# A change to a kernel

A Trainium2 kernel in raw Bass. Each change is traced through the code before it is run; then its result is given, and at the end why.

## The inputs

From the reference program:

~~~python
D_MODEL = 1024
BATCH = 1
SEQ = 512
DEPTH = 1
CHUNK = 64
Q_BLOCK = 128
D_CONV = D_MODEL // 2
CONV_WIDTH = 31
N_DIFF_HEADS = 4
DIFF_HEAD_DIM = 64
VALUE_HEAD_DIM = 2 * DIFF_HEAD_DIM
D_ATTN = N_DIFF_HEADS * VALUE_HEAD_DIM
D_IN = 2 * D_CONV + 3 * D_ATTN
REL_BUCKETS = 32
REL_MAX_DIST = 128
N_EXPERTS = 32
TOP_K = 4
D_FF = D_MODEL
SWIGLU_LIMIT = 7.0
SWIGLU_ALPHA = 1.702
MOE_BLOCK = 128
EPS = 1e-5
kernel_name = "hybrid_conv_diffattn_moe_block"
_drawn_inputs = setup_inputs
def setup_inputs(seed: int = 0) -> dict:
    key = jax.random.key(seed)
    ks = jax.random.split(key, 21)
    f32 = jnp.float32
    def nrm(k, shape, scale):
        return jax.random.normal(k, shape, f32) * scale
    return {
        "x": nrm(ks[0], (BATCH, SEQ, D_MODEL), 1.0),
        "norm_mix_g": 1.0 + nrm(ks[1], (DEPTH, D_MODEL), 0.02),
        "w_in": nrm(ks[2], (DEPTH, D_MODEL, D_IN), D_MODEL ** -0.5),
        "conv_w": nrm(ks[3], (DEPTH, CONV_WIDTH, D_CONV), CONV_WIDTH ** -0.5),
        "conv_b": nrm(ks[4], (DEPTH, D_CONV), 0.01),
        "conv_ln_g": 1.0 + nrm(ks[5], (DEPTH, D_CONV), 0.02),
        "conv_ln_b": nrm(ks[6], (DEPTH, D_CONV), 0.01),
        "q_norm_g": 1.0 + nrm(ks[7], (DEPTH, 2, DIFF_HEAD_DIM), 0.02),
        "k_norm_g": 1.0 + nrm(ks[8], (DEPTH, 2, DIFF_HEAD_DIM), 0.02),
        "lambda_qk": nrm(ks[9], (DEPTH, 4, DIFF_HEAD_DIM), 0.1),
        "subln_g": 1.0 + nrm(ks[10], (DEPTH, VALUE_HEAD_DIM), 0.02),
        "rel_bias": nrm(ks[11], (REL_BUCKETS, N_DIFF_HEADS), 0.5),
        "w_out": nrm(ks[12], (DEPTH, D_CONV + D_ATTN, D_MODEL), (D_CONV + D_ATTN) ** -0.5),
        "norm_ffn_g": 1.0 + nrm(ks[13], (DEPTH, D_MODEL), 0.02),
        "router_w": nrm(ks[14], (DEPTH, D_MODEL, N_EXPERTS), D_MODEL ** -0.5),
        "router_b": nrm(ks[15], (DEPTH, N_EXPERTS), 0.01),
        "w_gate_up": nrm(ks[16], (DEPTH, N_EXPERTS, D_MODEL, 2 * D_FF), D_MODEL ** -0.5),
        "b_gate_up": nrm(ks[17], (DEPTH, N_EXPERTS, 2 * D_FF), 0.01),
        "w_down": nrm(ks[18], (DEPTH, N_EXPERTS, D_FF, D_MODEL), D_FF ** -0.5),
        "b_down": nrm(ks[19], (DEPTH, N_EXPERTS, D_MODEL), 0.01),
    }
def setup_inputs(seed=0):
    import zlib
    import numpy as np
    out = dict(_drawn_inputs(seed))
    spreads = {}
    factors = {'conv_b': 3.393, 'conv_ln_b': 3.882, 'router_b': 3.047, 'b_gate_up': 8.0, 'b_down': 8.0}
    for name, (base, spread) in spreads.items():
        noise = np.random.default_rng([zlib.crc32(name.encode()), seed]).standard_normal(out[name].shape)
        drawn = base * np.exp(spread * noise) if base else spread * noise
        out[name] = __import__('jax').numpy.asarray(drawn.astype(out[name].dtype))
    for name, factor in factors.items():
        out[name] = (out[name] * factor).astype(out[name].dtype)
    return out
~~~

## The kernel

This version passes the check below. Parts that the changes do not touch are left out, as marked.

~~~python
import math
from contextlib import ExitStack
import concourse.bass as bass
from concourse import mybir
F32 = mybir.dt.float32
F32R = mybir.dt.float32r
I32 = mybir.dt.int32
U32 = mybir.dt.uint32
ALU = mybir.AluOpType
ACT = mybir.ActivationFunctionType
AX = mybir.AxisListType
P = 128
S, D = 512, 1024
T, KT = S // P, D // P
DC = 512
# ... lines 16 to 31 left out
HALF_COLS = HALVES_N + OVER + 5
# ... lines 33 to 35 left out
CW = 2048
RING, FRONT_RING, HI = 12, 6, 3
N_FRONT = 14
AHEAD = 3
PER_ITEM = 12
UP, DOWN = 8, 4
PE_TAPS, FIRST_TAPS = 24, 16
def bucket_onehot():
    import numpy as np
    half = BUCKETS // 2
# ... lines 46 to 58 left out
def build(nc, x, norm_mix_g, w_in, conv_w, conv_b, conv_ln_g, conv_ln_b, q_norm_g, k_norm_g,
# ... lines 60 to 62 left out
    with ctx:
# ... lines 64 to 68 left out
        ring = at("ring", [P, RING, CW], F32, 0)
# ... lines 70 to 74 left out
        ident = at("ident", [P, P], F32, c0)
# ... lines 76 to 104 left out
        half_e_i = at("half_e_i", [1, HALF_COLS], I32, c0 + 4768)
# ... lines 106 to 149 left out
        hn = at("hn", [P, T, D], F32, r0 + 49152)
# ... lines 151 to 174 left out
        sel_rows = at("sel_rows", [P, T, P], F32, r0 + 17920)
        sel0 = at("sel0", [P, T, AHEAD - 1, P], F32, r0 + 45056)
        xg = at("xg", [P, D], F32, r0 + 16384)
# ... lines 178 to 188 left out
        xg_half = at("xg_half", [P, 512], F32, r0)
# ... lines 190 to 196 left out
        def bank(i, n=1):
            return psum[:, i * 512:(i + n) * 512]
# ... lines 199 to 204 left out
        slot_loaded = [sem(f"slot_loaded{s}") for s in range(RING)]
# ... lines 206 to 215 left out
        hi_ready, lo_ready, chunk_used = sem("hi_ready"), sem("lo_ready"), sem("chunk_used")
# ... lines 217 to 283 left out
        HALVES = (slice(0, S // 2), slice(S // 2, S))
# ... lines 285 to 289 left out
        units = [(qb, h) for qb in range(T) for h in range(H)]
        FRONT_SLOT = [0, 1, 2, 3, 4, 5, 0, 1, 2, 3, 0, 1, 2, 3]
        FRONT_USES = [FRONT_SLOT.count(s) for s in range(RING)]
        def slot(number):
            return (number + FRONT_RING) % RING
        def loads(body, number):
# ... lines 296 to 301 stand in the diff
            return 2 * p + 2 if isinstance(p, int) else p * 2 + 2
        def half(p):
            return 2 * p + 1 if isinstance(p, int) else p * 2 + 1
        def up_chunk(item, k):
            return chunk(item - 1, UP + k)
        def down_chunk(item, j):
            return chunk(item, 2 * UP + j)
        def full_chunk(p, n):
            return p * PER_ITEM + 38 + n
        FIRST_HI = HI
# ... lines 312 to 314 left out
        def _(sp):
            for t in range(T):
                sp.dma_start(h1[:, t, :], x[t * P:(t + 1) * P, :]).then_inc(x_loaded[t], 16)
            for c in range(N_FRONT):
                if c == FRONT_RING:
                    sp.wait_ge(brow_evac, H + 1)
                    sp.dma_start(bias_rows.rearrange("h (p c) -> p h c", p=P), rows_st[:, :, :]).then_inc(bias_stored, 16)
                    sp.wait_ge(bias_stored, 16)
                    sp.dma_start(bias_raw[:, :, :], bias_rows[:, P - 1:P - 1 + P * (REL - 1)]
                                 .rearrange("h (p c) -> p h c", c=REL - 1)[:, :, 0:S]).then_inc(bias_loaded, 16)
                if c >= FRONT_RING:
                    sp.wait_ge(chunk_used, max(b for b in range(c) if FRONT_SLOT[b] == FRONT_SLOT[c]) + 1)
                if c < 4:
                    first = (c % 2) * DC + (c // 2) * 256
                    src, parts = w_in[:, first:first + 256], KT
                    if c == 0:
                        sp.dma_start(ring[:, 0, 0:CW // 2].rearrange("p (k n) -> p k n", k=4),
                                     src[0:512, :].rearrange("(k p) n -> p k n", p=P)).then_inc(half_loaded, 16)
                        sp.dma_start(ring[:, 0, CW // 2:CW].rearrange("p (k n) -> p k n", k=4),
                                     src[512:1024, :].rearrange("(k p) n -> p k n", p=P)).then_inc(slot_loaded[0], 16)
                        continue
                elif c < 10:
                    g, kh = IN_PART[c]
                    src, parts = w_in[kh * 512:(kh + 1) * 512, g * DC:(g + 1) * DC], 4
                else:
                    n, kh = W_OUT[c - 10]
                    src, parts = w_out[kh * 512:(kh + 1) * 512, n * 512:(n + 1) * 512], 4
# ... lines 342 to 349 stand in the diff
            def load_first(m):
                if m < 2 * UP:
                    load_up(m, m // UP, m % UP)
                else:
                    load_down(m, 0, m - 2 * UP)
            sp.wait_ge(chunk_used, 11)
            load_first(6)
            sp.wait_ge(scores_done, len(units))
            for m in (1, 2, 3):
                load_first(m)
            sp.wait_ge(max_ready, 2 * len(units))
            load_first(0)
            sp.wait_ge(chunk_used, 12)
            for part in range(2):
                sp.dma_start(b_raw[part * E:(part + 1) * E, :], b_gate_up).then_inc(braw_loaded, 16)
            for part in range(2, 4):
                for a in range(2):
                    sp.dma_start(b_raw[part * E:(part + 1) * E, :].rearrange("e (c a n) -> e c a n", a=2, n=512)[:, :, a, :],
                                 b_gate_up.rearrange("e (c a n) -> e c a n", a=2, n=512)[:, :, 1 - a, :]).then_inc(braw_loaded, 16)
            load_first(7)
            sp.wait_ge(pv_done, len(units))
            load_first(4)
            load_first(5)
            for m in range(8, 2 * UP + DOWN):
                if m == PER_ITEM - 3:
                    sp.wait_ge(hn_stored, 16 * T)
                if m == PER_ITEM - 2:
                    sp.wait_ge(bhl_ready, 2)
                if m == PER_ITEM - 1:
                    sp.wait_ge(bhl_moved, 16)
                if m >= PER_ITEM:
                    sp.wait_ge(chunk_used, chunk(0, m) - PER_ITEM + 1)
                elif m >= FRONT_RING:
                    last = max(c for c in range(N_FRONT) if FRONT_SLOT[c] == slot(m))
# ... lines 384 to 406 stand in the diff
            sp.wait_ge(items_ready, 1)
            last = sp.value_load(last_pair_i[0:1, 0:1], min_val=HALVES_N, max_val=HALVES_N + OVER)
            up_of(half(1), expert_at(half_e_i, 1))
            for j in range(DOWN):
                sp.wait_ge(chunk_used, down_chunk(2, j) - PER_ITEM + 1)
                load_down(2 * UP + j, 2, j)
            with sp.Fori(1, last) as p:
                e_full = expert_at(full_e_i, p + FULL_AT)
                e_half = expert_at(half_e_i, p)
                e_next = expert_at(half_e_i, p + 1)
                up_of(full(p), e_full)
# ... lines 418 to 424 stand in the diff
            def const(ins):
                nonlocal n
                n += 1
                ins.then_inc(consts, 1)
                pool.wait_ge(consts, n)
            const(nc.gpsimd.memset(ident[:, :], 0.0))
            const(nc.gpsimd.memset(tri[:, :], 1.0))
            const(nc.gpsimd.affine_select(out=ident[:, :], in_=ident[:, :], compare_op=ALU.not_equal,
# ... lines 433 to 483 left out
            pool.wait_ge(chunk_used, N_FRONT - 2)
# ... lines 485 to 491 left out
            pool.wait_ge(chunk_used, N_FRONT)
# ... lines 493 to 499 left out
            def gather(n, index):
                if isinstance(n, int) and n == 1:
# ... lines 502 to 506 left out
                pool.indirect_dma_start(
                    out=xg[:, :], out_offset=None, in_=hn_rows,
                    in_offset=bass.IndirectOffsetOnAxis(ap=index, axis=0), bounds_check=last_token,
                    oob_is_err=False).then_inc(xg_loaded, 16)
            def scatter_rows(t):
                pool.wait_ge(pay_ready, 1)
                for j in range(TOPK):
                    pool.indirect_dma_start(
                        out=slot_table, out_offset=bass.IndirectOffsetOnAxis(ap=dest[:, t, j:j + 1], axis=0),
# ... lines 516 to 527 left out
            nc.gpsimd.memset(xg[:, :], 0.0).then_inc(xg_cleared, 1)
# ... lines 529 to 544 left out
            def landed(n):
# ... lines 546 to 563 left out
            def load_full_list(p):
                row = pool.value_load(full_row_i[0:1, bass.ds(p + FULL_AT, 1)], min_val=0, max_val=E * S)
                pool.dma_start(slots[:, FULL_IN, :], slot_table[bass.ds(row, P), :]).then_inc(full_list, 16)
            def load_half_list(p):
                row = pool.value_load(half_row_i[0:1, bass.ds(p, 1)], min_val=0, max_val=E * S)
                for part in range(2):
                    pool.dma_start(slots[part * 64:(part + 1) * 64, HALF_IN, :],
                                   slot_table[bass.ds(row, HALF_SLOTS), :]).then_inc(half_list, 16)
            def gather_half(p):
# ... lines 573 to 576 left out
                pool.wait_ge(list_step, 1 if isinstance(p, int) else p * 5 - 6)
# ... lines 578 to 584 left out
            def move_half(p):
# ... lines 586 to 589 left out
                pool.wait_ge(list_step, 3 if isinstance(p, int) else p * 5 - 2)
# ... lines 591 to 634 left out
        def _(act):
# ... lines 636 to 646 left out
            def hi_front(c):
                act.wait_ge(slot_loaded[FRONT_SLOT[c]], 16 * FRONT_SLOT[:c + 1].count(FRONT_SLOT[c]))
                if c >= HI:
                    act.wait_ge(chunk_used, c - HI + 1)
                nc.scalar.activation(whi[:, c % HI, :], ring[:, FRONT_SLOT[c], :], ACT.Copy).then_inc(hi_ready, 1)
# ... lines 652 to 656 left out
            nc.scalar.activation(whi[:, 0, 0:CW // 2], ring[:, 0, 0:CW // 2], ACT.Copy).then_inc(half_hi, 1)
            act.wait_ge(gmix_loaded, 16)
            turned_hi(0, 3)
            act.wait_ge(slot_loaded[0], 16)
            nc.scalar.activation(whi[:, 0, CW // 2:CW], ring[:, 0, CW // 2:CW], ACT.Copy).then_inc(hi_ready, 1)
# ... lines 662 to 665 left out
            def sigmoid_of(block):
# ... lines 667 to 670 left out
                else:
                    act.wait_ge(chunk_used, 2 * (block // 2) + 2)
# ... lines 673 to 681 left out
            def diagonals(first, last):
                act.wait_ge(cw_ready, 1)
                act.wait_ge(chunk_used, 6 if last <= FIRST_TAPS else 8)
                for w in range(first, last):
                    place = diag[:, w, :] if w < FIRST_TAPS else diag_late[:, w - FIRST_TAPS, :]
# ... lines 687 to 692 left out
            def squares(which, t):
# ... lines 694 to 696 left out
                else:
                    act.wait_ge(chunk_used, 6 + 2 * which)
# ... lines 699 to 711 left out
            def v_out(t):
                if t < T - 1:
                    act.wait_ge(v_done, t + 1)
                else:
                    act.wait_ge(chunk_used, 10)
# ... lines 717 to 751 left out
            def o_out(i):
                qb, h = units[i]
                cols = slice(h * DV, (h + 1) * DV)
# ... lines 755 to 760 left out
            def o_root(first, end):
                of = slice(first * H, end * H)
# ... lines 763 to 818 left out
            def root(t):
                act.wait_ge(h1_done, t + 1)
                nc.scalar.activation(hn[:, t, :], h1[:, t, :], ACT.Square, accum_out=ss2[:, t:t + 1]).then_inc(act_step, 1)
# ... lines 822 to 832 left out
                nc.scalar.activation(lgT[:, :], bank(LOGITS[t])[:, 0:P], ACT.Copy).then_inc(lgT_evac, 1)
            def store(t):
                act.wait_ge(hn_ready, t + 1)
                act.dma_start(hn_rows[t * P:(t + 1) * P, :], hn[:, t, :]).then_inc(hn_stored, 16)
            def gates_exp(t):
                act.wait_ge(top_ready, t + 1)
# ... lines 839 to 845 stand in the diff
            act.wait_ge(scores_done, len(units))
            bias_high()
            o_high(T - 1)
            root(0)
            turned(0)
            root(1)
# ... lines 852 to 866 left out
            act.wait_ge(chunk_used, N_FRONT)
# ... lines 868 to 884 left out
            def y_out(n, place=FULL_OUT):
                act.wait_ge(chunk_used, down_chunk(n, DOWN - 1) + 1)
                act.wait_ge(gates_ready, n + 1)
                act.wait_ge(y_free, n + 1)
                nc.scalar.activation(y_sb[:, :], bank(4, 2), ACT.Copy,
                                     scale=slots[:, place, 1:2].bitcast(F32)).then_inc(y_ready, 1)
            def y_half_out(n, source=4, end=2 * UP + DOWN):
                act.wait_ge(chunk_used, chunk(n, end))
                act.wait_ge(gates_ready, n + 1)
# ... lines 894 to 906 stand in the diff
                elif isinstance(p, int) and p == 0:
# ... lines 908 to 914 stand in the diff
                    act.wait_ge(act_ready, item)
                for part in range(2):
                    cols = slice(part * 512, (part + 1) * 512)
                    nc.scalar.activation(sig[:, cols], bank(2 * part, 2).rearrange("p (f two) -> p two f", two=2)[:, 0, :],
                                         ACT.Silu, scale=ALPHA).then_inc(sig_ready, 1)
            def silu_half(item):
                act.wait_ge(up_done, item + 1)
                act.wait_ge(act_ready, item)
                nc.scalar.activation(sig[:, 0:512], bank(0, 2).rearrange("p (f two) -> p two f", two=2)[:, 0, :],
# ... lines 924 to 942 left out
            def beside_full(p):
                for k in range(3):
                    hi_up(p, k)
                y_out(full(p) - 2)
# ... lines 947 to 951 left out
                silu_full(full(p))
            def beside_half(p):
                if isinstance(p, int) and p == 0:
# ... lines 955 to 960 left out
                silu_half(full(p) + 1)
# ... lines 962 to 979 left out
            act.wait_ge(chunk_used, chunk(0, UP - 1) + 1)
# ... lines 981 to 994 left out
        def _(dve):
# ... lines 996 to 1021 left out
            TT(wlo[:, 0, 0:CW // 2], ring[:, 0, 0:CW // 2], whi[:, 0, 0:CW // 2].bitcast(F32), ALU.subtract).then_inc(half_lo, 1)
            turned_lo(0, 3)
            dve.wait_ge(hi_ready, 1)
            TT(wlo[:, 0, CW // 2:CW], ring[:, 0, CW // 2:CW], whi[:, 0, CW // 2:CW].bitcast(F32), ALU.subtract).then_inc(lo_ready, 1)
# ... lines 1026 to 1171 left out
            def add_tile(j):
# ... lines 1173 to 1175 left out
                else:
                    dve.wait_ge(chunk_used, 10 + n + 1)
# ... lines 1178 to 1226 left out
            def add_rest(t):
                if t < T - 1:
                    dve.wait_ge(out_done, t + 1)
                else:
                    dve.wait_ge(chunk_used, N_FRONT)
# ... lines 1232 to 1263 left out
            def place():
# ... lines 1265 to 1291 left out
            def lo_item(body, number):
                dve.wait_ge(hi_ready, chunk(body, number) + 1)
# ... lines 1294 to 1333 left out
            def order():
                nc.vector.memset(full_e[:, E + OVER:FULL_COLS], 0.0).then_inc(tables_ready, 1)
                nc.vector.memset(half_e[:, HALVES_N + 1:HALF_COLS], 0.0).then_inc(tables_ready, 1)
                nc.vector.memset(half_e_i[0:1, HALVES_N + 1:HALF_COLS], 0).then_inc(tables_ready, 1)
# ... lines 1338 to 1341 left out
                key, rank, first, limit, flag = (f96[0:96, c:c + 1] for c in (0, 1, 2, 3, 4))
# ... lines 1343 to 1353 left out
                TS(table[:, 0:E], iota_e[0:96, :], rank, first, ALU.is_equal, ALU.mult).then_inc(tables_ready, 1)
# ... lines 1355 to 1362 left out
            def items():
# ... lines 1364 to 1368 left out
                COPY(half_e_i[0:1, 0:HALVES_N + 1], halves[0:1, :]).then_inc(tables_ready, 1)
# ... lines 1370 to 1495 left out
        def _(pe):
            MM = nc.tensor.matmul
# ... lines 1498 to 1508 left out
            def bias_row(h):
                MM(bank(ROW_BANK[h]), tab_b[:, h, :], oneh[:, 0:512], start=True, stop=True)
                MM(bank(0)[:, h * P:(h + 1) * P], tab_b[:, h, :], oneh[:, 512:REL], start=True, stop=True).then_inc(brow_done, 1)
# ... lines 1512 to 1517 left out
            def block_of(c, o):
# ... lines 1519 to 1521 left out
                for k in range(KT):
# ... lines 1523 to 1529 left out
                    ins = split_mm(bank(2 * c + o), W_hi[:, wc], W_lo[:, wc], uT_hi[:, k, :], uT_lo[:, k, :],
                                   first=(k == 0), last=(k == KT - 1))
                if o == 1:
                    ins.then_inc(chunk_used, 1)
# ... lines 1534 to 1556 left out
            for c in range(4, 8):
# ... lines 1558 to 1565 left out
                for o in range(4):
                    for kk in range(4):
                        k, cols = 4 * kh + kk, slice(o * P, (o + 1) * P)
                        wk = slice(kk * 512, (kk + 1) * 512)
                        ins = split_mm(bank(QK_BANK[c // 2 - 2] + o), uT_hi[:, k, cols], uT_lo[:, k, cols], W_hi[:, wk], W_lo[:, wk],
                                       first=(c % 2 == 0 and kk == 0), last=(c % 2 == 1 and kk == 3))
                    if o == 3:
                        ins.then_inc(chunk_used, 1)
# ... lines 1574 to 1577 left out
            def value_tile(t):
# ... lines 1579 to 1585 left out
                for c in (8, 9):
                    pe.wait_ge(lo_ready, c + 1)
                    W_hi, W_lo = whi[:, c % HI, :], wlo[:, FRONT_SLOT[c], :]
                    for kk in range(4):
                        k, wk = 4 * (c - 8) + kk, slice(kk * 512, (kk + 1) * 512)
                        ins = split_mm(bank(V_BANK[t]), uT_hi[:, k, cols], uT_lo[:, k, cols], W_hi[:, wk], W_lo[:, wk],
                                       first=(c == 8 and kk == 0), last=(c == 9 and kk == 3))
                    if t == T - 1:
                        ins.then_inc(chunk_used, 1)
# ... lines 1595 to 1608 left out
            def scores(i):
# ... lines 1610 to 1614 left out
                for n, (q_part, k_part) in enumerate(((qT_hi, kT_hi), (qT_lo, kT_hi), (qT_hi, kT_lo))):
                    for m in range(2):
                        half = slice(m * DH, (m + 1) * DH)
                        ins = MM(bank(2 * (i % 2) + m)[:, 0:nk], q_part[half, h, qb * P:(qb + 1) * P],
                                 k_part[half, h, 0:nk], start=(n == 0), stop=(n == 2))
                ins.then_inc(scores_done, 1)
            def mean():
                pe.wait_ge(conv_sum, 1)
                for c in range(4):
                    ins = MM(bank(SPARE_BANK), inv_dc[:, :], acc[:, c, :], start=(c == 0), stop=(c == 3))
                ins.then_inc(mean_done, 1)
            def variance():
                pe.wait_ge(squared, 2)
                for c in range(4):
                    ins = MM(bank(SPARE_BANK), inv_dc[:, :], ln_tmp[:, c, :], start=(c == 0), stop=(c == 3))
                ins.then_inc(var_done, 1)
            def half_rows(o, c, t, done):
                n, kh = W_OUT[c - 10]
                W_hi, W_lo = whi[:, c % HI, :], wlo[:, FRONT_SLOT[c], :]
                rows_hi, rows_lo = (conv_hi, conv_lo) if kh == 0 else (uT_hi[:, 4:8, :], uT_lo[:, 4:8, :])
                for kk in range(4):
                    cols, wk = slice(t * P, (t + 1) * P), slice(kk * 512, (kk + 1) * 512)
                    ins = split_mm(o, rows_hi[:, kk, cols], rows_lo[:, kk, cols], W_hi[:, wk], W_lo[:, wk],
                                   first=(kk == 0), last=(kk == 3))
                if done is not None:
                    ins.then_inc(done, 1)
            def tile_of_conv(j):
# ... lines 1642 to 1644 left out
                for before in range(j):
                    if CONV_BANK[before] == CONV_BANK[j] and CONV_BANK[j] not in CONV_BANK[before + 1:j]:
                        pe.wait_ge(h1_conv, before + 1)
# ... lines 1648 to 1653 left out
                half_rows(bank(CONV_BANK[j]), c, j % T, tile_done if j % T < T - 1 else chunk_used)
# ... lines 1655 to 1660 left out
            def turn_o(t):
# ... lines 1662 to 1664 left out
                for h in range(H):
                    ins = nc.tensor.transpose(bank(t)[:, h * P:(h + 1) * P], o_tok[:, t, h * DV:(h + 1) * DV], ident[:, :])
                ins.then_inc(oT_done, 1)
            def values(i):
# ... lines 1669 to 1674 left out
                for kb in range(qb + 1):
                    ins = MM(bank(VALUE_BANK + i % 2)[:, 0:DV], pdT[:, i % 2, kb * P:(kb + 1) * P],
                             v_tok[:, kb, h * DV:(h + 1) * DV], start=(kb == 0), stop=(kb == qb))
                ins.then_inc(pv_done, 1)
            for i in range(len(units)):
# ... lines 1680 to 1693 left out
                for kb in range(qb + 1):
                    ins = nc.tensor.transpose(bank(TURN_BANK)[:, kb * P:(kb + 1) * P], pd[:, i % 2, kb * P:(kb + 1) * P], ident[:, :])
                ins.then_inc(pdT_done, 1)
                if i + 1 == len(units):
                    for t in range(T - 1):
                        turn_o(t)
# ... lines 1700 to 1705 stand in the diff
                    pe.wait_ge(lo_ready, N_FRONT)
                    pe.wait_ge(h1_conv, 2 * T)
                if t == 0 and n == 0:
                    pe.wait_ge(o_evac, 2 * len(units))
                if t >= 2:
                    pe.wait_ge(h1_done, t - 1)
                o = 6 - 2 * (t % 2)
                if t == T - 1:
                    done = chunk_used
# ... lines 1715 to 1717 left out
            def turn_h1(t):
# ... lines 1719 to 1721 left out
                for k in range(KT):
                    ins = nc.tensor.transpose(bank(0, 2)[:, k * P:(k + 1) * P], h1[:, t, k * P:(k + 1) * P], ident[:, :])
                ins.then_inc(hnT_done, 1)
            def logits(t):
# ... lines 1726 to 1734 left out
                for k in range(0, KT, GROUPS):
                    for j in range(GROUPS):
                        ins = MM(bank(LOGITS[t])[j * E:(j + 1) * E, 0:P], rw[:, k + j, :],
                                 hnT[:, t % 2, (k + j) * P:(k + j + 1) * P], start=(k == 0), stop=(k == KT - GROUPS))
                ins.then_inc(lgT_done, 1)
            def turn_lg(t):
                pe.wait_ge(lgT_evac, t + 1)
                MM(bank(LOGITS[t])[:, P:P + E], lgT[:, :], fold[:, :], start=True, stop=True).then_inc(logits_done, 1)
            def ranks_of_earlier(t):
# ... lines 1744 to 1749 left out
                for s in range(t):
                    pe.wait_ge(mask_ready, s + 1)
                    MM(bank(RANKS[t])[:, 0:E], ones_r[:, :], mask_r[:, s, :], start=(s == 0), stop=False)
            def ranks(t):
                pe.wait_ge(mask_ready, t + 1)
                MM(bank(RANKS[t])[:, 0:E], tri_r[:, :], mask_r[:, t, :], start=(t == 0), stop=True).then_inc(rank_done, 1)
            def first_slots_of(t):
                for e in range(1, AHEAD):
                    pe.wait_ge(sel0_ready, (AHEAD - 1) * t + e)
                    ins = MM(bank(4)[:, 496 + e:497 + e], sel0[:, t, e - 1, :], token_no[:, t:t + 1],
                             start=(t == 0 and e == 1), stop=(t == T - 1 and e == AHEAD - 1))
                if t == T - 1:
                    ins.then_inc(slot0_done, 1)
            def first_rows(t, half):
                pe.wait_ge(rows_chosen, t + 1)
                pe.wait_ge(hn_ready, t + 1)
# ... lines 1766 to 1773 stand in the diff
            out_half(0, 1)
            out_half(0, 0)
            turn_o(T - 1)
            out_half(1, 0)
            turn_h1(0)
# ... lines 1779 to 1809 left out
            def counts():
                pe.wait_ge(mask_copied, T)
                pe.wait_ge(slot0_ready, 1)
                for t in range(T):
                    MM(bank(4)[0:96, 128:129], mask[:, t, :, :].rearrange("p r e -> p (r e)"), ones[:, 0:1],
                       start=(t == 0), stop=(t == T - 1))
                for t in range(T):
                    ins = MM(bank(4)[0:96, 132:132 + E], ones[:, 0:96], mask[:, t, 0, :], start=(t == 0), stop=(t == T - 1))
                ins.then_inc(sort_step, 1)
            def prefix():
                pe.wait_ge(tables_ready, 5)
                MM(bank(4)[0:96, 128:129], tri[0:96, 0:96], table[:, 72:73], start=True, stop=True).then_inc(sort_step, 1)
            def item_table():
                pe.wait_ge(tables_ready, 9)
                pe.wait_ge(numbers_ready, 5)
                MM(bank(5)[:, 128:128 + E + OVER], e96[:, :], table[:, 0:E + OVER], start=True, stop=True)
                MM(bank(5)[:, 192:193 + OVER], ones[0:96, :], table[:, E + OVER:73], start=True, stop=True).then_inc(sort_step, 1)
            def turn_gates():
                pe.wait_ge(gd_ready, 1)
                for t in range(T):
                    ins = nc.tensor.transpose(bank(4)[0:3 * E, t * P:(t + 1) * P], mask[:, t, :, :].rearrange("p r e -> p (r e)"),
                                              ident[:, :])
                ins.then_inc(gdT_done, 1)
            def transpose_xg(n):
                pe.wait_ge(xg_loaded, n * 16)
                if isinstance(n, int) and n == 1:
                    pe.wait_ge(xgT_ready, 2)
                else:
                    pe.wait_ge(aT_ready, n * 2 if not isinstance(n, int) or n > 2 else 2)
# ... lines 1839 to 1845 stand in the diff
            def transpose_act(n):
                pe.wait_ge(act_ready, n + 1)
                for half in range(2):
                    for k in range(4):
                        ins = nc.tensor.transpose(bank(6 + half)[:, k * P:(k + 1) * P],
                                                  act_pair(half * 2 + k // 2)[:, :, k % 2], ident[:, :])
                    ins.then_inc(aT_done, 1)
# ... lines 1853 to 1859 stand in the diff
                for k in range(4):
                    ins = nc.tensor.transpose(bank(6)[:, k * P:(k + 1) * P], act_pair(k // 2)[:, :, k % 2], ident[:, :])
                ins.then_inc(aT_half_done, 1)
            def use_up(body, number, k):
                pe.wait_ge(lo_ready, chunk(body, number) + 1)
                W_hi, W_lo = whi[:, hi_of(number), :], wlo[:, slot(number), :]
                for o in range(4):
                    cols = slice(o * 512, (o + 1) * 512)
                    ins = split_mm(bank(o), xT_hi[:, k, :], xT_lo[:, k, :], W_hi[:, cols], W_lo[:, cols],
                                   first=(k == 0), last=False)
                ins.then_inc(chunk_used, 1)
            def bias_up(n):
                pe.wait_ge(sel_up_ready, n + 1)
                for o in range(4):
                    rows = slice(2 * E * (o % 2), 2 * E * (o % 2 + 1))
                    cols = slice(o // 2 * 1024, o // 2 * 1024 + 512)
                    ins = MM(bank(o), sel_up[rows, :], b_hl[rows, cols], start=False, stop=True)
                ins.then_inc(up_done, 1)
            def bias_half(n):
                pe.wait_ge(sel_up_ready, n + 1)
                for o in range(2):
# ... lines 1881 to 1895 stand in the diff
                    a_cols = slice(k % 4 // 2 * 64, k % 4 // 2 * 64 + 64)
                    for t in range(2):
                        ins = MM(bank(bank_of)[t * 64:(t + 1) * 64, :], aT_half[:, k // 4 * 2 + k % 2, a_cols],
                                 ring[:, slot(number), kk * D + t * 512:kk * D + (t + 1) * 512], start=(k == 0), stop=(k == KT - 1))
                ins.then_inc(chunk_used, 1)
            def use_full(n, number):
                pe.wait_ge(lo_ready, n + 1)
                place = (number - UP + 38) % HI if number < 2 * UP else (number - 2 * UP + 46) % HI
                return whi[:, place, :], wlo[:, slot(number), :]
            def use_up_full(p, k):
                W_hi, W_lo = use_full(full_chunk(p, k), UP + k)
                for o in range(4):
                    cols = slice(o * 512, (o + 1) * 512)
                    ins = split_mm(bank(o), xT_hi[:, k, :], xT_lo[:, k, :], W_hi[:, cols], W_lo[:, cols],
                                   first=(k == 0), last=False)
                ins.then_inc(chunk_used, 1)
            def use_down_full(p, j):
                W_hi, W_lo = use_full(full_chunk(p, UP + j), 2 * UP + j)
                for kk in range(2):
                    k = 2 * j + kk
                    for o in range(2):
                        cols = slice(kk * D + o * 512, kk * D + (o + 1) * 512)
                        ins = split_mm(bank(4 + o), aT_hi[:, k, :], aT_lo[:, k, :], W_hi[:, cols], W_lo[:, cols],
                                       first=(k == 0), last=(k == KT - 1))
                ins.then_inc(chunk_used, 1)
            def bias_down(t):
# ... lines 1922 to 1926 left out
                for n in range(2):
                    ins = MM(bank(4 + n), gate_hl[:, t, :], b_dhl[:, n * 512:(n + 1) * 512], start=True, stop=True)
                ins.then_inc(bias_dn_done, 1)
            def use_down(body, number, j):
                pe.wait_ge(lo_ready, chunk(body, number) + 1)
                W_hi, W_lo = whi[:, hi_of(number), :], wlo[:, slot(number), :]
                for kk in range(2):
                    k = 2 * j + kk
                    for o in range(2):
                        cols = slice(kk * D + o * 512, kk * D + (o + 1) * 512)
                        ins = split_mm(bank(4 + o), aT_hi[:, k, :], aT_lo[:, k, :], W_hi[:, cols], W_lo[:, cols],
                                       first=(k == 0), last=(k == KT - 1))
                ins.then_inc(chunk_used, 1)
# ... lines 1940 to 1964 left out
            def up_full(p):
                pe.wait_ge(lin_ready, full(p))
# ... lines 1967 to 1971 left out
                bias_up(full(p))
            def down_half(p):
# ... lines 1974 to 1976 left out
                for j in range(DOWN):
                    use_down_half(half(p), j)
            def up_half(p):
                n = full(p) + 1
                pe.wait_ge(lin_ready, n)
                pe.wait_ge(xT_half_ready, p + 1)
                for k in range(UP):
                    if k == 2:
                        transpose_act(full(p))
                    use_up_half(n, k)
                bias_half(n)
            def down_full(p):
                transpose_xg(p + 3)
                pe.wait_ge(y_ready, full(p))
# ... lines 1991 to 2017 left out
                up_full(p)
                down_half(p)
                up_half(p)
                down_full(p)
            turn_half_act(half(last))
# ... lines 2023 to 2029 stand in the diff
def kernel(**inputs):
    import numpy as np
    import concourse.bacc as bacc
    from concourse.bass_utils import run_bass_kernel_spmd
    nc = bacc.Bacc("TRN2", target_bir_lowering=False, num_devices=1)
# ... lines 2035 to 2047 left out
~~~

## The check

Each version is built for the chip and then run in the instruction-level simulator with its race detector on. The run must end, and the outputs must be finite and agree with the reference within bounds. A version can fail by a data race, a semaphore race, a deadlock, NaN or inf, wrong values, a read of memory that it has not written, or a refusal by the build. The simulator fills memory that was never written with NaN and refuses most reads of bytes that still belong to an earlier tile.

## Change 1, to the kernel above

~~~diff
--- before.py
+++ after.py
@@ -296,6 +296,8 @@
             return (body + number // PER_ITEM + FRONT_USES[slot(number)] + 1) * 16
         def chunk(body, number):
             return body * PER_ITEM + number + N_FRONT
+        def pair_of(number):
+            return slot(number // 2 * 2) if number % (2 * UP) >= UP and number < 2 * UP else slot(number)
         def hi_of(number):
             return (number + N_FRONT) % HI
         def full(p):
@@ -342,8 +344,8 @@
                 sp.dma_start(ring[:, FRONT_SLOT[c], :].rearrange("p (k n) -> p k n", k=parts),
                              src.rearrange("(k p) n -> p k n", p=P)).then_inc(slot_loaded[FRONT_SLOT[c]], 16)
             def load_up(number, expert, k):
-                sp.dma_start(ring[:, slot(number), :], w_gate_up[expert, k * P:(k + 1) * P, :]
-                             ).then_inc(slot_loaded[slot(number)], 16)
+                rows = w_gate_up[expert, k // 2 * 2 * P:(k // 2 + 1) * 2 * P, :].rearrange("(p k) n -> p k n", k=2)
+                sp.dma_start(ring[:, slot(number), :], rows[:, k % 2, :]).then_inc(slot_loaded[slot(number)], 16)
             def load_down(number, expert, j):
                 src = w_down[expert, j * 2 * P:(j + 1) * 2 * P, :].rearrange("(p k) n -> p (k n)", p=P)
                 sp.dma_start(ring[:, slot(number), :], src).then_inc(slot_loaded[slot(number)], 16)
@@ -384,23 +386,22 @@
                     sp.wait_ge(chunk_used, last + 1)
                 load_first(m)
             def up_of(item, expert):
-                for k in range(UP):
-                    sp.wait_ge(chunk_used, up_chunk(item, k) - PER_ITEM + 1)
-                    sp.dma_start(ring[:, slot(UP + k), :],
-                                 w_gate_up[bass.ds(expert, 1), k * P:(k + 1) * P, :]
-                                 .rearrange("a p n -> (a p) n")).then_inc(slot_loaded[slot(UP + k)], 16)
-            def down_of(item, expert, first=2 * UP):
+                for k in range(0, UP, 2):
+                    sp.wait_ge(chunk_used, up_chunk(item, k + 1) - PER_ITEM + 1)
+                    sp.dma_start(ring[:, slot(UP + k):slot(UP + k) + 2, :].rearrange("p k n -> p (k n)"),
+                                 w_gate_up[bass.ds(expert, 1) if not isinstance(expert, int) else slice(expert, expert + 1),
+                                           k * P:(k + 2) * P, :]
+                                 .rearrange("a (p k) n -> (a p) (k n)", k=2)).then_inc(slot_loaded[slot(UP + k)], 16)
+            def down_of(item, expert, first=2 * UP, step=1):
                 for j in range(DOWN):
-                    n = first + j
+                    n = first + j * step
                     sp.wait_ge(chunk_used, chunk(item, n) - PER_ITEM + 1)
                     sp.dma_start(ring[:, slot(n), :],
                                  w_down[bass.ds(expert, 1), j * 2 * P:(j + 1) * 2 * P, :]
                                  .rearrange("a (p k) n -> (a p) (k n)", p=P)).then_inc(slot_loaded[slot(n)], 16)
             def expert_at(table_i, index):
                 return sp.value_load(table_i[0:1, bass.ds(index, 1)], min_val=0, max_val=E - 1)
-            for k in range(UP):
-                sp.wait_ge(chunk_used, up_chunk(2, k) - PER_ITEM + 1)
-                load_up(UP + k, 2, k)
+            up_of(2, 2)
             for j in range(DOWN):
                 sp.wait_ge(chunk_used, down_chunk(1, j) - PER_ITEM + 1)
                 load_down(2 * UP + j, 1, j)
@@ -418,7 +419,7 @@
                 down_of(half(p), e_half)
                 up_of(half(p) + 2, e_next)
                 down_of(full(p), e_full)
-            down_of(half(last), expert_at(half_e_i, last), UP)
+            down_of(half(last), expert_at(half_e_i, last), UP, 2)
         @block.gpsimd
         def _(pool):
             n = 0
@@ -839,7 +840,8 @@
                 nc.scalar.activation(gates[:, t, 0:4], top8[:, t, 0:4], ACT.Exp, bias=gates[:, t, 4:5],
                                      accum_out=gates[:, t, 5:6]).then_inc(gate_exp, 1)
             def hi_item(body, number):
-                act.wait_ge(slot_loaded[slot(number)], loads(body, number))
+                landed = slot_loaded[pair_of(number) if body > 0 else slot(number)]
+                act.wait_ge(landed, loads(body, number))
                 act.wait_ge(chunk_used, chunk(body, number) - HI + 1)
                 nc.scalar.activation(whi[:, hi_of(number), :], ring[:, slot(number), :], ACT.Copy).then_inc(hi_ready, 1)
             hi_item(0, 0)
@@ -894,13 +896,13 @@
                 act.wait_ge(y_free, n)
                 nc.scalar.activation(y_half[:, :], bank(source), ACT.Copy,
                                      scale=slots[:, HALF_OUT, 1:2].bitcast(F32)).then_inc(y_ready, 1)
-            def high_of(place, where, arrived, passed):
-                act.wait_ge(slot_loaded[where], arrived)
+            def high_of(place, where, landing, arrived, passed):
+                act.wait_ge(slot_loaded[landing], arrived)
                 act.wait_ge(chunk_used, passed)
                 nc.scalar.activation(whi[:, place, :], ring[:, where, :], ACT.Copy).then_inc(hi_ready, 1)
             def hi_up(p, k):
                 before = up_chunk(full(p), k - HI) if k >= HI else down_chunk(full(p) - 2, k + 1)
-                high_of((38 + k) % HI, slot(UP + k), loads(full(p) - 1, UP + k), before + 1)
+                high_of((38 + k) % HI, slot(UP + k), pair_of(UP + k), loads(full(p) - 1, UP + k), before + 1)
             def hi_down(p, j):
                 if j == HI:
                     before = down_chunk(full(p), 0)
@@ -908,7 +910,7 @@
                     before = down_chunk(1, j + 1)
                 else:
                     before = up_chunk(full(p), UP - HI + j)
-                high_of((46 + j) % HI, slot(2 * UP + j), loads(full(p), 2 * UP + j), before + 1)
+                high_of((46 + j) % HI, slot(2 * UP + j), slot(2 * UP + j), loads(full(p), 2 * UP + j), before + 1)
             def silu_full(item):
                 act.wait_ge(up_done, item + 1)
                 if not (isinstance(item, int) and item == 0):
@@ -1700,6 +1702,8 @@
                 if i >= 1:
                     values(i - 1)
             values(len(units) - 1)
+            def every_second(rows, k):
+                return rows[:, k // 2 * 2 * P:(k // 2 + 1) * 2 * P].rearrange("p (d two) -> p d two", two=2)[:, :, k % 2]
             def out_half(t, n):
                 pe.wait_ge(mix_attn, t + 1)
                 if t == 0 and n == 1:
@@ -1766,8 +1770,7 @@
                 if t == 0:
                     pe.wait_ge(h1_done, T - 1)
                 for k in range(4):
-                    d = (half * 4 + k) * P
-                    ins = MM(bank(6 + half)[:, k * P:(k + 1) * P], hn[:, t, d:d + P], sel_rows[:, t, :],
+                    ins = MM(bank(6 + half)[:, k * P:(k + 1) * P], every_second(hn[:, t, :], half * 4 + k), sel_rows[:, t, :],
                              start=(t == 0 and k == 0), stop=(t == T - 1 and k == 3))
                 if t == T - 1:
                     ins.then_inc(xgT_done, 1)
@@ -1839,7 +1842,7 @@
                 for half in range(2):
                     for k in range(4):
                         ins = nc.tensor.transpose(bank(6 + half)[:, k * P:(k + 1) * P],
-                                                  xg[:, (half * 4 + k) * P:(half * 4 + k + 1) * P], ident[:, :])
+                                                  every_second(xg[:, :], half * 4 + k), ident[:, :])
                     ins.then_inc(xgT_done, 1)
             def act_pair(j):
                 return act_sb[:, j * 2 * P:(j + 1) * 2 * P].rearrange("p (f two) -> p f two", two=2)
@@ -1853,7 +1856,7 @@
             def turn_half(p):
                 pe.wait_ge(xg_half_loaded, p * 16)
                 for k in range(4):
-                    ins = nc.tensor.transpose(bank(7)[:, k * P:(k + 1) * P], xg_half[:, k * P:(k + 1) * P], ident[:, :])
+                    ins = nc.tensor.transpose(bank(7)[:, k * P:(k + 1) * P], every_second(xg_half[:, :], k), ident[:, :])
                 ins.then_inc(xg_halfT_done, 1)
             def turn_half_act(n):
                 pe.wait_ge(act_ready, n + 1)
@@ -1881,15 +1884,16 @@
                     ins = MM(bank(o), sel_up[:, :], b_hl[:, o * 1024:o * 1024 + 512], start=False, stop=True)
                 ins.then_inc(up_done, 1)
             def use_up_half(item, k):
-                pe.wait_ge(slot_loaded[slot(UP + k)], loads(item - 1, UP + k))
+                if k % 2 == 0:
+                    pe.wait_ge(slot_loaded[pair_of(UP + k)], loads(item - 1, UP + k))
                 x_cols = slice(k // 4 * 64, k // 4 * 64 + 64)
                 for o in range(2):
                     for t in range(2):
                         ins = MM(bank(o)[t * 64:(t + 1) * 64, :], xT_half[:, k % 4, x_cols],
                                  ring[:, slot(UP + k), (2 * o + t) * 512:(2 * o + t + 1) * 512], start=(k == 0), stop=False)
                 ins.then_inc(chunk_used, 1)
-            def use_down_half(item, j, bank_of=4, first=2 * UP):
-                number = first + j
+            def use_down_half(item, j, bank_of=4, first=2 * UP, step=1):
+                number = first + j * step
                 pe.wait_ge(slot_loaded[slot(number)], loads(item, number))
                 for kk in range(2):
                     k = 2 * j + kk
@@ -2023,7 +2027,7 @@
             pe.wait_ge(lin_ready, half(last) + 1)
             pe.wait_ge(aT_half_ready, last)
             for j in range(DOWN):
-                use_down_half(half(last), j, 0, UP)
+                use_down_half(half(last), j, 0, UP, 2)
 _INS = ["x", "norm_mix_g", "w_in", "conv_w", "conv_b", "conv_ln_g", "conv_ln_b", "q_norm_g", "k_norm_g",
         "lambda_qk", "subln_g", "rel_bias", "w_out", "norm_ffn_g", "router_w", "router_b",
         "w_gate_up", "b_gate_up", "w_down", "b_down"]
~~~

### Trace

1. Inventory, in diff order.
- `pair_of(number)` is added: a slot index used to choose a `slot_loaded` semaphore.
- `load_up`: source rows of `w_gate_up` become pairs (two consecutive rows per partition); same destination slot and semaphore.
- `up_of`: one DMA per two slots, one increment, waits on k + 1, int experts accepted.
- `down_of`: gains `step`. The `load_up` loop for item 2 becomes `up_of(2, 2)`.
- Last `down_of`: step 2.
- ACT `hi_item`, `high_of`, `hi_up`, `hi_down`: semaphore index separated from ring index.
- PE `every_second`: stride-2 column view, used in `first_rows` (`hn`), `transpose_xg` (`xg`) and `turn_half` (`xg_half`), into banks 6 and 7.
- `use_up_half`: waits only at even k. `use_down_half`: step, and step 2 in its last call.

2. Slot arithmetic. `slot(n) = (n + 6) % 12`. Numbers 0..7 take slots 6,7,8,9,10,11,0,1. Numbers 8..15 take 2..9. Numbers 16..19 take 10,11,0,1. The slices `slot(UP + k):slot(UP + k) + 2` for k = 0,2,4,6 are 2:4, 4:6, 6:8, 8:10, all inside RING = 12 with no wrap. `pair_of` gives 2,2,4,4,6,6,8,8 for 8..15 and plain `slot` for 16..19. It matches the semaphore that `up_of` increments.

3. Operand shapes of the new DMA. Destination: `[128, 2, 2048]` flattened to `[128, 4096]`, contiguous because each slot is CW = 2048. Source: `[1, 256, 2048]`, split with k = 2 into p = 128, then `(a p) (k n)`. Rows are whole, so k and n merge into a 4096-element run of 16 KiB. Dimension a is 1, the form `down_of` has in the same rearrangement. For `up_of(2, 2)` the slice 2:3 keeps dimension a. Partitions are dim 0 on both sides, as the Trainium skill's DMA page requires. One run per partition is nowhere near that page's descriptor limit. The shapes close.

4. Do the two loaders put the same rows in the same place? `up_of` at pair q: partition p receives rows 256q + 2p, then 256q + 2p + 1, so slot k holds row 256(k//2) + 2p + k%2. `load_up` slices rows 256(k//2)..+256, splits `(p k)` with k = 2 and takes `[:, k % 2, :]`: the same row. For k = 5: rows 512..767, partition p gets 512 + 2p + 1 in both.

5. Does every activation meet that row order? `every_second(rows, k)` takes columns 256(k//2) + 2d + k%2 for d = 0..127.
- Item 0: `first_rows` uses `half * 4 + k` on `hn[:, t, :]`; output row d is that feature. k = 5 gives 512 + 2d + 1, a match.
- `transpose_xg`: same index on `xg`, a match.
- Half items: `xg_half` is 512 wide, and `xT_half[:, k % 4, x_cols]` takes the columns of partition group k//4. For k = 6, turned index 2 gives 256 + 2d in the group for the second 512 features, hence 768 + 2d. The weight slot holds 256·3 + 2p = 768 + 2p. This matches, given the group split that the old contiguous transpose and unchanged `x_cols` encode.

The gathers producing `xg_half` are left out; the layout follows from those printed consumers. The router uses `hnT` and `rw`, neither permuted. `bias_up` and `bias_half` add over output columns, which do not move. Down weights keep their own pairing with `act_pair`. Is a stride of 2 legal on TensorE? Partitions still come from dim 0 and the step is 2 fp32 elements along the row, as in `act_pair(...)[:, :, k % 2]`. Legal; the SBUF page describes later dims as element steps within the row.

6. Semaphore values. `FRONT_USES` is 3 for slots 0..3, 1 for 4 and 5, 0 for 6..11. Slot 2: front leaves 48, number 8 in body 0 makes 64, `up_of(2, 2)` makes 80. `loads(1, 8) = (1 + 0 + 3 + 1) * 16 = 80`. For number 9 the wait is now on slot 2 with `loads(1, 9)`: slot 3 also has 3 front uses, so 80. Pair 4/5: numbers 10, 11, both `// 12 = 0` and both front use 1: `loads(1, 11) = 48`; slot 4 holds 16, 32, 48. Pair 6/7: numbers 12, 13, both `// 12 = 1`, uses 0: 48; slot 6 has 16 (number 0), 32 (number 12), 48. Pair 8/9: numbers 14, 15, likewise 48. Thus each odd member needs exactly its even partner's value.

7. Body 0 is the suspect: item 1 (numbers 8..15) is still loaded singly by `load_first`. Would a paired wait miss the odd slot? `hi_item` chooses `pair_of(number) if body > 0 else slot(number)`, so body 0 waits on slot 3 for number 9. `use_up_half` has no such exception. Its first item: `up_half(p)` has n = full(p) + 1, waiting `xT_half_ready, p + 1`; with p = 0 that is item 3. The SP calls `up_of(half(1), ...)`, also item 3, with a paired load. Items 0, 1 and 2 correspond to AHEAD = 3. The prologue calls on PE and ACT are left out; the printed half path begins at 3. Nothing printed pairs a body-0 wait.

8. Overwrite order in `up_of`. Item 2, k = 0 waits `chunk(1, 9) - 12 + 1 = chunk(0, 9) + 1 = 24`: chunks 22 and 23, held in slots 2 and 3, are used. k = 6 waits for chunk 29. In the loop, p = 1: `up_of(4)` at k = 0 waits until item 3's k = 0 and 1 have been used. For full items, PE's `chunk_used` follows `lo_ready`, which follows `hi_ready`, so ACT and DVE reads of both slots are over and ACT's waits have passed before the next increment. For half items PE itself reads the ring; its odd k follows the even k's wait on PE, and that wait covers one DMA carrying both slots. Full completion at 16 means all data landed, by the DMA page.

9. Could the later wait close a cycle? SP order: up full(p), down half(p), up half(p) + 2, down full(p); PE consumes in that order. `up_of(item, k)` waits for ups of the preceding item, whose loads stand earlier on SP. For the preceding item's k + 1 no load behind this wait is needed. `hi_up(p, 2)` needs pair 4/5, which waits for that same earlier item's k = 3. No cycle.

10. The last downs. Numbers become 8, 10, 12, 14, slots 2, 4, 6, 8: precisely the slots whose semaphores stayed current. A step of 1 would have used slot 3, whose semaphore stopped. With last = 5, item 11: slot 6 is at `loads(10, 12) = 192` after item 11's up, and the last load brings 208 = `loads(11, 12)`. The SP wait at 14 is `chunk(10, 14) + 1`, item 11's k = 6 used. PE then makes four `chunk_used` increments as before, so `y_half_out`'s totals by `end` are unaffected. Slots 3, 5 and 7 are neither overwritten nor read here. PE reads with the same step, so j pairs with the same `w_down` rows.

11. Remaining names: `hi_down` passes `slot(2 * UP + j)` as both ring slot and landing semaphore, unchanged. `hi_down` and `hi_up` are the printed callers of `high_of`, with five arguments each. `every_second` is defined in the PE body before `out_half` and is used only afterwards. The keyword `k=2` in `rearrange` does not alter the Python k.

12. Weighing. No fault is met in the printed lines. The riskiest new access is the odd slot of a pair, read without its own wait; it is closed by `slot_loaded[pair_of(UP + k)]` at even k together with the single two-slot DMA, and by `body > 0` for item 1. The residue is unprinted prologue calls. The forecast is a pass.

Verdict before the run: it passes the check (chance of passing: 90 in 100).

### Result

The version passed the check. It also gave the right result on a Trainium2 chip.

## Why change 1 passed

A near version deadlocked:

~~~text
DeadlockException: Deadlock detected!
simulate(): machine quiescent with 21 timeline(s) still parked — deadlock:
  The program has branches, so an instruction said to be still to come may never run.
  Core 0: PE is stuck at I-5206 (Matmult, kernel.py:1902): slot_loaded3 (Sem107) is 80 and must be >= 560. Everything found on this core that adds to it has run; SP I-528 (DMACopy, kernel.py:399) is the last in program order.
  Core 0: SP is stuck at I-5236 (EventSemaphore, just after kernel.py:399): barrier_Pool_Activation_PE_DVE_SP_release (Sem97) is 0 and must be >= 1. PL I-5239 (EventSemaphore) would add 4, but comes 10 instructions after I-949, where PL is stuck.
[cut]
~~~

From that version to this one:

~~~diff
--- before.py
+++ after.py
@@ -393,7 +393,7 @@
                                            k * P:(k + 2) * P, :]
                                  .rearrange("a (p k) n -> (a p) (k n)", k=2)).then_inc(slot_loaded[slot(UP + k)], 16)
-            def down_of(item, expert, first=2 * UP):
+            def down_of(item, expert, first=2 * UP, step=1):
                 for j in range(DOWN):
-                    n = first + j
+                    n = first + j * step
                     sp.wait_ge(chunk_used, chunk(item, n) - PER_ITEM + 1)
                     sp.dma_start(ring[:, slot(n), :],
@@ -420,5 +420,5 @@
                 up_of(half(p) + 2, e_next)
                 down_of(full(p), e_full)
-            down_of(half(last), expert_at(half_e_i, last), UP)
+            down_of(half(last), expert_at(half_e_i, last), UP, 2)
         @block.gpsimd
         def _(pool):
@@ -1893,6 +1893,6 @@
                                  ring[:, slot(UP + k), (2 * o + t) * 512:(2 * o + t + 1) * 512], start=(k == 0), stop=False)
                 ins.then_inc(chunk_used, 1)
-            def use_down_half(item, j, bank_of=4, first=2 * UP):
-                number = first + j
+            def use_down_half(item, j, bank_of=4, first=2 * UP, step=1):
+                number = first + j * step
                 pe.wait_ge(slot_loaded[slot(number)], loads(item, number))
                 for kk in range(2):
@@ -2028,5 +2028,5 @@
             pe.wait_ge(aT_half_ready, last)
             for j in range(DOWN):
-                use_down_half(half(last), j, 0, UP)
+                use_down_half(half(last), j, 0, UP, 2)
 _INS = ["x", "norm_mix_g", "w_in", "conv_w", "conv_b", "conv_ln_g", "conv_ln_b", "q_norm_g", "k_norm_g",
         "lambda_qk", "subln_g", "rel_bias", "w_out", "norm_ffn_g", "router_w", "router_b",
~~~

Most fragile is the last half item, whose down chunks reuse the up slots. `up_of` now increments only `slot_loaded[slot(UP + k)]` for even k, so after body 0 the semaphores of slots 3, 5, 7 and 9 get nothing from up loads. `loads(item, number)` assumes one increment per body. That rule comes from the code.

The near version walked numbers 8, 9, 10, 11. At number 9 PE needs `loads(31, 9)` = (31 + 0 + 3 + 1) * 16 = 560, item 31 being `half(15)`. Slot 3 had 48 from the front, 16 from number 9 in body 0 and 16 from the last down load: the 80 in the message. SP had issued everything that adds to it, so PE waits for ever.

With `down_of(..., UP, 2)` and `use_down_half(..., 0, UP, 2)` the numbers are 8, 10, 12, 14 and the slots 2, 4, 6, 8, which every body after body 0 increments once. For number 10 the wait is `loads(31, 10)` = 528: item 31's up load leaves 512 and the down load adds 16. Elsewhere `pair_of` sends ACT's odd reads to the even semaphore, `use_up_half` covers its odd k by the wait at even k, and `body > 0` exempts item 1. `every_second` gives the activations the row order of both loaders.

The trace in hindsight. The forecast was right. Step 10 decided it: it named slot 3 as the semaphore that stopped, which is the near version's deadlock, and showed the even slots current. Steps 4 to 6 close row order and counts. Step 10's last = 5 was only an example; the message's 560 implies last = 15, and the same formula holds there. Step 7 inferred that the singly loaded item 1 never reaches `use_up_half`, from printed calls and AHEAD = 3, with the prologues left out, and step 5 inferred the `xT_half` group split. The pass supports both.

To carry over. When two ring slots are merged into one DMA with one increment, check every wait on the partner slot's semaphore, including a tail that reuses those slots for other data under a count formula that assumes one increment per body.
